# A change to a kernel

A Trainium2 kernel in raw Bass. Each change is traced through the code before it is run; then its result is given, and at the end why.

## The inputs

From the reference program:

~~~python
D_MODEL = 1024
BATCH = 1
SEQ = 256
DEPTH = 2
CHUNK = 64
N_MIXERS = 2
NORM_EPS = 1e-6
ATTN_HEADS = 16
ATTN_KV_HEADS = 4
ATTN_HEAD_DIM = 64
ATTN_GROUP = ATTN_HEADS // ATTN_KV_HEADS
ATTN_WINDOW = 128
WINDOW_CHUNKS = ATTN_WINDOW // CHUNK
ROPE_THETA = 10000.0
ATTN_IN_DIM = (ATTN_HEADS + 2 * ATTN_KV_HEADS) * ATTN_HEAD_DIM
HGRN_HEADS = 8
HGRN_KEY_DIM = D_MODEL // HGRN_HEADS
HGRN_VAL_DIM = D_MODEL // HGRN_HEADS
HGRN_IN_DIM = 4 * D_MODEL
PEER_HEADS = 8
PEER_N_KEYS = 128
PEER_N_EXPERTS = PEER_N_KEYS * PEER_N_KEYS
PEER_TOPK = 16
PEER_QUERY_DIM = 256
PEER_HALF = PEER_QUERY_DIM // 2
PEER_BLOCK = 128
N_ATTN_LAYERS = (DEPTH + N_MIXERS - 1) // N_MIXERS
N_HGRN_LAYERS = DEPTH // N_MIXERS
kernel_name = "hybrid_swa_hgrn2_peer_trunk"
_drawn_inputs = setup_inputs
def setup_inputs(seed: int = 0) -> dict:
    key = jax.random.key(seed)
    ks = jax.random.split(key, 16)
    f32 = jnp.float32
    nrm = lambda k, shape, scale: jax.random.normal(k, shape, f32) * scale
    return {
        'x': nrm(ks[0], (BATCH, SEQ, D_MODEL), 1.0),
        'mixer_norm': 1.0 + nrm(ks[1], (DEPTH, D_MODEL), 0.01),
        'attn_w_in': nrm(ks[2], (N_ATTN_LAYERS, D_MODEL, ATTN_IN_DIM), D_MODEL ** -0.5),
        'attn_sinks': nrm(ks[3], (N_ATTN_LAYERS, ATTN_HEADS), 0.5),
        'attn_w_out': nrm(ks[4], (N_ATTN_LAYERS, ATTN_HEADS * ATTN_HEAD_DIM, D_MODEL), (ATTN_HEADS * ATTN_HEAD_DIM) ** -0.5),
        'hgrn_w_in': nrm(ks[5], (N_HGRN_LAYERS, D_MODEL, HGRN_IN_DIM), D_MODEL ** -0.5),
        'hgrn_lb_raw': nrm(ks[6], (N_HGRN_LAYERS, HGRN_HEADS * HGRN_KEY_DIM), 0.5),
        'hgrn_out_norm': 1.0 + nrm(ks[7], (N_HGRN_LAYERS, HGRN_VAL_DIM), 0.01),
        'hgrn_w_out': nrm(ks[8], (N_HGRN_LAYERS, D_MODEL, D_MODEL), D_MODEL ** -0.5),
        'ffn_norm': 1.0 + nrm(ks[9], (DEPTH, D_MODEL), 0.01),
        'peer_w_q': nrm(ks[10], (DEPTH, D_MODEL, PEER_HEADS * PEER_QUERY_DIM), D_MODEL ** -0.5),
        'peer_sub_keys': nrm(ks[11], (DEPTH, PEER_HEADS, 2, PEER_N_KEYS, PEER_HALF), PEER_HALF ** -0.5),
        'peer_u': nrm(ks[12], (DEPTH, PEER_N_EXPERTS, D_MODEL), D_MODEL ** -0.5),
        'peer_v': nrm(ks[13], (DEPTH, PEER_N_EXPERTS, D_MODEL), D_MODEL ** -0.5),
        'final_norm': 1.0 + nrm(ks[14], (D_MODEL,), 0.01),
    }
def setup_inputs(seed=0):
    import zlib
    import numpy as np
    out = dict(_drawn_inputs(seed))
    spreads = {}
    factors = {'mixer_norm': 6.552,
     'attn_sinks': 8.0,
     'hgrn_out_norm': 42.442,
     'ffn_norm': 25.16,
     'peer_sub_keys': 2.669,
     'peer_u': 2.932,
     'final_norm': 33.047}
    for name, (base, spread) in spreads.items():
        noise = np.random.default_rng([zlib.crc32(name.encode()), seed]).standard_normal(out[name].shape)
        drawn = base * np.exp(spread * noise) if base else spread * noise
        out[name] = __import__('jax').numpy.asarray(drawn.astype(out[name].dtype))
    for name, factor in factors.items():
        out[name] = (out[name] * factor).astype(out[name].dtype)
    return out
~~~

## The kernel

This version passes the check below. Parts that the changes do not touch are left out, as marked.

~~~python
from contextlib import ExitStack
import numpy as np
import concourse.bass as bass
from concourse import mybir
F32 = mybir.dt.float32
U32 = mybir.dt.uint32
ALU = mybir.AluOpType
ACT = mybir.ActivationFunctionType
AX = mybir.AxisListType.X
P = 128
TILES = 2
D = 1024
KT = D // P
EPS = 1e-6
HALF = 512
ITERS = 4
GQ, HD = 4, 64
QK = (GQ + 1) * HD
AW = (GQ + 2) * HD
AIN = KT * AW
# ... lines 21 to 25 left out
PH, KEYS, TOPK = 8, 128, 16
# ... lines 27 to 29 left out
RING = 8
DIAGS = 4
PER = PH * TOPK
# ... lines 33 to 39 stand in the diff
ROUTE_PE = (103, 105, 0, 16, 40)
# ... lines 41 to 57 left out
    return ap.rearrange("p (n w) -> p n w", n=n)
# ... lines 59 to 65 stand in the diff
            return ctx.enter_context(nc.sbuf_tensor(name, shape, dtype))
        def ps(name, shape):
            return ctx.enter_context(nc.psum_tensor(name, shape, F32))
        def sem(name):
            return ctx.enter_context(nc.semaphore(name))
        ring = sb("ring", [P, RING * 2 * D])
        wmix = sb("wmix", [P, 2, 5 * D])
# ... lines 73 to 80 stand in the diff
        amask = sb("amask", [P, 128 + 192])
# ... lines 82 to 93 left out
        rstd = sb("rstd", [P, 1])
# ... lines 95 to 121 left out
        def part(words):
            at[0] += words
            assert at[0] <= MIX
            return mix[:, at[0] - words:at[0]]
        rot_c = part(QK)
        rot_s = part(QK)
# ... lines 128 to 134 stand in the diff
        pT = part(GQ * 2 * P)
# ... lines 136 to 157 left out
        acc = ps("acc", [P, D])
        y = ps("y", [P, D])
        rbank = ps("rbank", [P, HALF])
        ab = ps("ab", [P, 2, HALF])
# ... lines 162 to 172 stand in the diff
        slot_in = [sem(f"slot_in{k}") for k in range(RING)]
        out_done = sem("out_done")
# ... lines 175 to 184 stand in the diff
        a_o, a_on_ready, a_oT_ps, a_oT_ready = sem("a_o"), sem("a_on_ready"), sem("a_oT_ps"), sem("a_oT_ready")
        a_outproj = sem("a_outproj")
        h_proj, h_act, h_gs, h_odd = sem("h_proj"), sem("h_act"), sem("h_gs"), sem("h_odd")
        h_factors, h_score, h_scT = sem("h_factors"), sem("h_score"), sem("h_scT")
        h_o, h_sq, h_ims, h_rstd = sem("h_o"), sem("h_sq"), sem("h_ims"), sem("h_rstd")
        h_on_ready, h_oT_ps, h_oT_ready = sem("h_on_ready"), sem("h_oT_ps"), sem("h_oT_ready")
        h_outproj = sem("h_outproj")
        r_proj, r_qT, r_score, r_top = sem("r_proj"), sem("r_qT"), sem("r_score"), sem("r_top")
        r_done, r_gate, g_shift, g_exp = sem("r_done"), sem("r_gate"), sem("g_shift"), sem("g_exp")
        ROPE = ((cos_t[:], cos), (sin_t[:], sin))
        EARLY = ((amask[:], masks_attn), (sink_t[:], sinks.to_broadcast([P, 4 * GQ])))
        LATE = ((lbr[:], lb_raw), (iota16[:], iota_in.to_broadcast([P, TOPK])), (hmask[:], masks_hgrn),
                (ogain[:], out_gain.to_broadcast([P, P])))
# ... lines 198 to 206 stand in the diff
            return ring[:, k * 2 * D + D:(k + 1) * 2 * D]
        def own_tile(p):
            return p % 2
        def norm_at(p, tail):
            return 2 * p + 2 + tail
        def evacuations(p):
            return 2 * p + 1
        def banks0(g):
            return (ab[:, 0], ab[:, 1], cbank[:]) if g % 2 == 0 else (acc[:, 0:HALF], acc[:, HALF:D], rbank[:])
# ... lines 216 to 223 left out
        def unit_phase(p, unit):
            return p + 1 if unit < 2 else p
# ... lines 226 to 245 stand in the diff
            def load_hgrn_out(tile, i):
                n = tile * ITERS + i
# ... lines 248 to 261 stand in the diff
                    r = q - HEAD - HGRN_PERIOD * i
# ... lines 263 to 265 left out
                    to = (1, 0) if last else (tile, i + 1)
# ... lines 267 to 270 left out
                    elif r == 37:
                        load_hgrn_out(*to)
# ... lines 273 to 317 stand in the diff
                        hgrn_loads(p, q)
# ... lines 319 to 326 stand in the diff
        @block.gpsimd
        def _(pool):
# ... lines 329 to 339 stand in the diff
                    out=ring[:, k * 2 * D:(k + 1) * 2 * D], out_offset=None, in_=experts,
# ... lines 341 to 343 left out
        def _(act):
            link = InOrder(act, act_done)
            def copy(to, of, scale=1.0):
                return act.activation(to, of, ACT.Copy, scale=scale)
            def norm_squares(k, tile):
                act.activation(xn[:, tile], h[:, tile], ACT.Square, accum_out=ss[:]).then_inc(ss_ready, 1)
            def norm_sqrt(k):
                act.wait_ge(ims_ready, k + 1)
                act.activation(rstd[:], ims[:], ACT.Sqrt).then_inc(rstd_ready, 1)
# ... lines 353 to 355 left out
            def norm_xT(k, side):
                act.wait_ge(xT_ps, 2 * k + 1)
                copy(xTs[:, side, 0:4], ab[:, 0].rearrange("p (k t) -> p k t", k=4)).then_inc(xT_act, 1)
# ... lines 359 to 364 left out
            def v0(g):
                act.wait_ge(a_proj, g + 1)
                copy(vA[:, g], banks0(g)[0][:, QK:AW]).then_inc(a_v, 1)
            def qk0(g):
                act.wait_ge(a_qkT_ps, g + 1)
                copy(kA[:, g], banks0(g)[1][:, 2 * P:3 * P])
                copy(qkT[:, g % 2], banks0(g)[1][:, 0:3 * P]).then_inc(a_qkT, 1)
            def exp0(g):
                side = sm[:, g % 2 * HALF:(g % 2 + 1) * HALF]
                exps(g, P, lambda c: bands(side, GQ)[:, c], lambda c: bands(side, GQ)[:, c])
            def pT0(g):
                act.wait_ge(a_pT_ps, g + 1)
                copy(pT[:, g % 2 * HALF:(g % 2 + 1) * HALF], banks0(g)[1]).then_inc(a_pT_act, 1)
# ... lines 378 to 389 stand in the diff
                    w = 192
                    if i == 0:
                        act.wait_ge(cleared, 1)
                    exps(n, w, lambda g: bands(sm[:, 0:GQ * w], GQ)[:, g], lambda g: bands(prob, GQ)[:, g, 2 * P - w:2 * P])
                elif r == 17:
                    act.wait_ge(a_pT_ps, ITERS + 2 * i + 1)
                    copy(pT[:, 0:HALF], ab[:, 1]).then_inc(a_pT_act, 1)
                elif r == 22:
                    act.wait_ge(a_oT_ps, n + 1)
                    copy(a_oT[:, n % 2], cbank[:, 256:512]).then_inc(a_oT_ready, 1)
            def hgrn(tile, i, r):
# ... lines 401 to 421 left out
                elif r == 32:
                    act.wait_ge(h_oT_ps, n + 1)
                    copy(h_oT, cbank[:, 0:256]).then_inc(h_oT_ready, 1)
            def route_copy(p, unit):
# ... lines 426 to 428 left out
                copy(rqT[:, cols], bands(rbank_of(u)[:], RHC)[:, cols]).then_inc(r_qT, 1)
# ... lines 430 to 434 left out
            def foreground(n):
# ... lines 436 to 443 left out
                    act.wait_ge(slots_free, n - DIAGS + 1)
# ... lines 445 to 460 stand in the diff
                for unit in range(2, UNITS):
# ... lines 462 to 465 left out
                if p == 3:
# ... lines 467 to 473 stand in the diff
                    act.wait_ge(h_ready, evacuations(p) + 1)
# ... lines 475 to 479 left out
                for unit in range(2):
                    if q == ROUTE_PE[unit] + 2:
                        route_copy(p, unit)
# ... lines 483 to 495 stand in the diff
            exp0(0)
# ... lines 497 to 510 left out
            pT0(3)
# ... lines 512 to 524 stand in the diff
                    foreground(p * PER + q)
                    beside(p, q)
            act.wait_ge(h_ready, evacuations(PHASES) - 1)
# ... lines 528 to 530 left out
        def _(dve):
            link = InOrder(dve, dve_done)
            def norm_ims(k):
# ... lines 534 to 550 stand in the diff
                dve.tensor_tensor(bands(rot_c, GQ + 1), qk, c.broadcast_to([P, GQ + 1, HD]), ALU.mult)
                dve.tensor_tensor(bands(rot_s, GQ + 1)[:, :, 0:32], qk[:, :, 32:64], sn[:, :, 0:32].broadcast_to(heads), ALU.mult)
                link(dve.tensor_tensor(bands(rot_s, GQ + 1)[:, :, 32:64], qk[:, :, 0:32], sn[:, :, 32:64].broadcast_to(heads), ALU.mult))
            def rotated(n):
                to = rqk[:, n % 2]
                dve.tensor_tensor(to[:, 0:QK], rot_c, rot_s, ALU.add)
                dve.tensor_tensor(to[:, QK:QK + HD], rot_c[:, QK - HD:QK], rot_s[:, QK - HD:QK], ALU.add).then_inc(a_rope, 1)
            def shifts(n, i, source):
# ... lines 559 to 563 left out
                dve.tensor_scalar(nm[:, g2], mxs[:, g2], -1.0, None, ALU.mult).then_inc(a_nm, 1)
# ... lines 565 to 569 left out
            def weigh(n, bank):
                dve.wait_ge(a_o, n + 1)
                dve.tensor_tensor(bands(a_on[:, n % 2], GQ), bands(bank[:, 0:GQ * HD], GQ),
                                  rden[:, n % 2].unsqueeze(2).broadcast_to([P, GQ, HD]), ALU.mult).then_inc(a_on_ready, 1)
# ... lines 574 to 576 left out
            def mask0(g):
                dve.wait_ge(a_score, g + 1)
                side = bands(sm[:, g % 2 * HALF:(g % 2 + 1) * HALF], GQ)
# ... lines 580 to 584 left out
            def attention(i, r):
# ... lines 586 to 592 stand in the diff
                    dve.wait_ge(a_score, n + 1)
                    for half, bank in ((0, ab[:, 1]), (1, cbank[:])):
                        last = dve.scalar_tensor_tensor(
                            bands(sm[:, 0:GQ * w], GQ)[:, half:GQ:2], bands(bank[:, 0:2 * w], 2),
                            HD ** -0.5, amask[:, 128:320].unsqueeze(1).broadcast_to([P, 2, w]), ALU.mult, ALU.add)
                    link(last)
                elif r == 14:
                    shifts(n, i, bands(sm[:, 0:GQ * w], GQ))
                elif r == 16:
                    denominators(n)
                elif r == 18:
                    dve.wait_ge(a_pT_ps, ITERS + 2 * i + 2)
                    dve.tensor_copy(pT[:, HALF:D], cbank[:]).then_inc(a_pT_dve, 1)
                elif r == 20:
                    weigh(n, cbank[:])
            def produce(level):
                to = kq[:, level % 2]
                if level == 1:
                    dve.tensor_tensor(to[:, 2 * P:4 * P], hq, pre, ALU.mult).then_inc(h_factors, 1)
                else:
                    dve.tensor_tensor(to, hkq, sufpre, ALU.mult).then_inc(h_factors, 1)
# ... lines 614 to 621 left out
            def consume(tile, i, level):
                dve.wait_ge(h_score, levels_before(tile, i) + level + 1)
                side = (cbank[:], ab[:, 1])[level % 2][:, 0:256]
# ... lines 625 to 664 left out
            def top(u, c):
                if c == scored(u).start:
                    dve.wait_ge(r_score, u + 1)
                source = rbank_of(u)[:, c * KEYS:(c + 1) * KEYS]
# ... lines 669 to 709 left out
            def compare(u):
# ... lines 711 to 714 left out
                to, shape = grid_of(u)
                link(dve.tensor_tensor(to, cabf[:, hs].rearrange("p h c k -> p (h c k)").unsqueeze(2).broadcast_to(shape),
                                       iota16[:].unsqueeze(1).broadcast_to(shape), ALU.is_equal))
            def pick(u):
                cs = scored(u)
                to = picks[:, cs].rearrange("p c (k a) -> p c k a", a=TOPK)
                link(dve.tensor_tensor(to, to, sif[:, cs].unsqueeze(2).broadcast_to([P, cs.stop - cs.start, TOPK, TOPK]), ALU.mult))
            def choose(u):
                hs = heads_of(u)
                p, count = u // UNITS, hs.stop - hs.start
                to, _ = grid_of(u)
# ... lines 726 to 730 left out
            def gates(u):
# ... lines 732 to 737 left out
                dve.tensor_tensor(gate[:, own_tile(p), here].rearrange("p (h k) -> p h k", k=TOPK), ge[:, hs],
                                  ginv[:, hs].unsqueeze(2).broadcast_to([P, count, TOPK]), ALU.mult).then_inc(r_gate, count)
# ... lines 740 to 756 left out
            def route_head(u, t):
# ... lines 758 to 768 left out
                    choose(u)
# ... lines 770 to 776 stand in the diff
            def beside(p, q):
                tile = 1 - own_tile(p)
# ... lines 779 to 790 stand in the diff
                    dve.wait_ge(lb_exp, 1)
# ... lines 792 to 794 left out
                    dve.tensor_scalar(one_lb[:], lb[:], -1.0, 1.0, ALU.mult, ALU.add).then_inc(lb_ready, 1)
# ... lines 796 to 798 left out
                if p == 3:
# ... lines 800 to 806 stand in the diff
                    if p == 0:
                        dve.wait_ge(a_outproj, 2 * ITERS)
                    else:
                        dve.wait_ge(h_outproj, p * ITERS)
                    add_up(tile, y[:])
                    if p == 0:
                        link(dve.memset(scT, 0.0))
# ... lines 814 to 830 stand in the diff
            denominators(0)
# ... lines 832 to 841 left out
            denominators(3)
# ... lines 843 to 851 stand in the diff
            for t in range(6):
# ... lines 853 to 859 left out
                    beside(p, q)
# ... lines 861 to 879 stand in the diff
                pe.wait_ge(a_rope, n + 1)
# ... lines 881 to 883 left out
            def project_out(n, c, j, w):
                last = nc.tensor.matmul(y[:, j * HALF:(j + 1) * HALF], a_oT[:, n % 2, c * P:(c + 1) * P],
                                        w[:, c * D + j * HALF:c * D + (j + 1) * HALF], start=n % ITERS == 0 and c == 0, stop=True,
                                        skip_group_check=True)
# ... lines 888 to 899 stand in the diff
                transpose_qk(g, banks0(g)[1])
# ... lines 901 to 909 left out
            def pt0(g):
                pe.wait_ge(a_exp, g + 1)
                side = sm[:, g % 2 * HALF:(g % 2 + 1) * HALF]
# ... lines 913 to 926 left out
            def out0(g):
                pe.wait_ge(a_oT_ready, g + 1)
                pe.wait_ge(wout0_in[g], 16)
                for c in range(2):
                    for j in range(2):
                        project_out(g, c, j, wout0(g))
# ... lines 933 to 948 stand in the diff
                    for g in range(GQ):
# ... lines 950 to 952 left out
                        at_ = g // 2 * w
# ... lines 954 to 956 left out
                elif r in (16, 17):
                    pe.wait_ge(a_exp, n + 1)
                    bank = (ab[:, 1], cbank)[r - 16]
                    for g in range(2 * (r - 16), 2 * (r - 16) + 2):
                        for b in range(2):
                            to = (g % 2 * 2 + b) * P
                            last = nc.tensor.transpose(bank[:, to:to + P], prob[:, (g * 2 + b) * P:(g * 2 + b + 1) * P], ident[:])
                    last.then_inc(a_pT_ps, 1)
                elif r == 19:
                    pe.wait_ge(a_pT_act, n + 1)
                    pe.wait_ge(a_pT_dve, i + 1)
# ... lines 968 to 982 stand in the diff
                    pe.wait_ge(whgrn_in[j], 16 * (n + 1))
# ... lines 984 to 991 left out
                else:
                    ks = (range(0, 3), range(3, 6), range(6, 8))[s - 4]
# ... lines 994 to 997 left out
            def scores(tile, i, level):
                pe.wait_ge(h_factors, levels_before(tile, i) + level + 1)
                if level == 1:
                    pe.wait_ge(h_gs, tile * ITERS + i + 1)
# ... lines 1002 to 1007 left out
            def hgrn(tile, i, r):
# ... lines 1009 to 1015 left out
                elif r == 26:
# ... lines 1017 to 1020 left out
                    for j in range(HH):
                        own = slice(j * P, (j + 1) * P)
                        to = cbank[:, 256 + j * P:256 + (j + 1) * P]
# ... lines 1024 to 1046 left out
                if c == scored(u).stop - 1 and ks[-1] == KT - 1:
                    last.then_inc(r_proj, 1)
# ... lines 1049 to 1058 stand in the diff
                pe.wait_ge(r_qT, u + 1)
                cs = scored(u)
                for c in range(cs.start, cs.stop):
                    last = nc.tensor.matmul(rbank_of(u)[:, c * KEYS:(c + 1) * KEYS], rqT[:, c],
# ... lines 1063 to 1069 stand in the diff
                for j in range(2):
                    last = nc.tensor.matmul(acc[:, j * HALF:(j + 1) * HALF], diag[:, n % DIAGS], v_rows(k)[:, j * HALF:(j + 1) * HALF],
                                            start=n % PER == 0, stop=True, skip_group_check=True)
# ... lines 1073 to 1084 stand in the diff
                        route_begin(u)
# ... lines 1086 to 1089 left out
                if p == 3:
# ... lines 1091 to 1101 stand in the diff
                        route_begin(u)
                    if 0 <= s < 2:
                        route_project(u, 2 * unit + s, range(KT))
# ... lines 1105 to 1119 stand in the diff
            s0(0)
# ... lines 1121 to 1142 left out
            out0(2)
# ... lines 1144 to 1158 stand in the diff
                        foreground(p * PER + q - 1)
                    beside(p, q)
            foreground(PHASES * PER - 1)
def shape_constants():
# ... lines 1163 to 1166 left out
    cos = np.concatenate([c, c], 1).reshape(TILES, P, HD).transpose(1, 0, 2)
    sin = np.concatenate([-s, s], 1).reshape(TILES, P, HD).transpose(1, 0, 2)
# ... lines 1169 to 1182 left out
def lay_out(a):
# ... lines 1184 to 1187 left out
    attn_in = np.stack([rows_by_partition(np.concatenate(
        [q[:, g * 256:(g + 1) * 256], k[:, g * 64:(g + 1) * 64], v[:, g * 64:(g + 1) * 64]], 1)).reshape(P, -1) for g in range(4)])
    attn_out = a["attn_w_out"][0].reshape(4, 2, P, D).transpose(0, 2, 1, 3).reshape(4, P, 2 * D)
# ... lines 1191 to 1193 left out
    wq = a["peer_w_q"].reshape(2, KT, P, ITERS, RHC, P).transpose(0, 3, 2, 1, 4, 5).reshape(2 * ITERS, P, -1)
# ... lines 1195 to 1207 stand in the diff
    from concourse.bass_utils import run_bass_kernel_spmd
# ... lines 1209 to 1216 left out
~~~

## The check

Each version is built for the chip and then run in the instruction-level simulator with its race detector on. The run must end, and the outputs must be finite and agree with the reference within bounds. A version can fail by a data race, a semaphore race, a deadlock, NaN or inf, wrong values, a read of memory that it has not written, or a refusal by the build. The simulator fills memory that was never written with NaN and refuses most reads of bytes that still belong to an earlier tile.

## Change 1, to the kernel above

~~~diff
--- before.py
+++ after.py
@@ -33,7 +33,8 @@
 PHASES = 4
 LOWEST = -3.4e38
 HEAD = 8
-ATTN_PERIOD = 20
+ATTN_HEAD = -6
+ATTN_PERIOD = 16
 HGRN_PERIOD = 17
 MIXED = 96
 UNITS = 5
@@ -59,7 +60,7 @@
 def levels_before(tile, i):
     per = LEVELS + 1
     return i * per if tile == 0 else ITERS * per + i * (per + 1)
-def trunk(nc, x, cos, sin, masks_attn, masks_hgrn, ident_in, iota_in, gains, sinks, lb_raw, out_gain,
+def trunk(nc, x, cos, sin, masks_attn, masks_hgrn, ident_in, iota_in, gains, mixer_gain, sinks, lb_raw, out_gain,
           attn_in, attn_out, hgrn_in, hgrn_out, route_w, experts, out):
     with ExitStack() as ctx:
         def sb(name, shape, dtype=F32):
@@ -73,8 +74,9 @@
         wroute = sb("wroute", [P, (KT + 1) * RHC * P])
         h = sb("h", [P, TILES, D])
         xn = sb("xn", [P, TILES, D])
-        xTs = sb("xTs", [P, 2, KT, P])
-        gain = sb("gain", [P, 2, D])
+        xTs = sb("xTs", [P, 3, KT, P])
+        gain = sb("gain", [P, D])
+        gainT = sb("gainT", [P, 2, KT])
         ident = sb("ident", [P, P])
         cos_t = sb("cos_t", [P, TILES, HD])
         sin_t = sb("sin_t", [P, TILES, HD])
@@ -128,7 +130,6 @@
         rqk = bands(part(2 * (QK + HD)), 2)
         qkT = bands(part(2 * 3 * P), 2)
         vA = bands(part(ITERS * HD), ITERS)
-        v_cur = part(HD)
         kA = bands(part(ITERS * P), ITERS)
         sm = part(2 * HALF)
         prob = part(GQ * 2 * P)
@@ -162,11 +163,9 @@
         cbank = ps("cbank", [P, HALF])
         x0_in, x1_in, ident_sem = sem("x0_in"), sem("x1_in"), sem("ident_sem")
         rope_in, early_in, late_in = sem("rope_in"), sem("early_in"), sem("late_in")
-        gain_in = [sem("gain_in0"), sem("gain_in1")]
+        gain_in, gainT_in = sem("gain_in"), sem("gainT_in")
         wattn0_in = [sem(f"wattn0_in{g}") for g in range(ITERS)]
         wout0_in = [sem(f"wout0_in{g}") for g in range(ITERS)]
-        wattn_in = [sem("wattn_in0"), sem("wattn_in1")]
-        wout_in = [sem("wout_in0"), sem("wout_in1")]
         whgrn_in = [sem("whgrn_in0"), sem("whgrn_in1")]
         whgrn_out_in = sem("whgrn_out_in")
         wroute_in = sem("wroute_in")
@@ -175,10 +174,11 @@
         dve_done, act_done = sem("dve_done"), sem("act_done")
         h_ready, ss_ready, ims_ready, rstd_ready = sem("h_ready"), sem("ss_ready"), sem("ims_ready"), sem("rstd_ready")
         norm_done = sem("norm_done")
-        xT_ps, xT_act, xT_dve = sem("xT_ps"), sem("xT_act"), sem("xT_dve")
+        xT_ps, xT_act, xT_dve, xT_mix = sem("xT_ps"), sem("xT_act"), sem("xT_dve"), sem("xT_mix")
         lb_zero, lb_exp, lb_ready = sem("lb_zero"), sem("lb_exp"), sem("lb_ready")
         cleared, warm_ready = sem("cleared"), sem("warm_ready")
         dots_ready, diag_ready, slots_free = sem("dots_ready"), sem("diag_ready"), sem("slots_free")
+        a_stash = sem("a_stash")
         a_proj, a_v, a_rope, a_qkT_ps, a_qkT = sem("a_proj"), sem("a_v"), sem("a_rope"), sem("a_qkT_ps"), sem("a_qkT")
         a_score, a_nm, a_exp = sem("a_score"), sem("a_nm"), sem("a_exp")
         a_pT_ps, a_pT_act, a_pT_dve = sem("a_pT_ps"), sem("a_pT_act"), sem("a_pT_dve")
@@ -198,9 +198,17 @@
         def win0(g):
             return ring[:, g * AIN:(g + 1) * AIN]
         def wout0(g):
-            if g < 2:
-                return ring[:, 4 * AIN + g * 2 * D:4 * AIN + (g + 1) * 2 * D]
-            return wmix[:, 1, (g - 2) * 2 * D:(g - 1) * 2 * D]
+            return wmix[:, g // 2, g % 2 * 2 * D:(g % 2 + 1) * 2 * D]
+        def stash(g):
+            return wmix[:, g // 2, 4 * D + g % 2 * AW:4 * D + (g % 2 + 1) * AW]
+        def slot_of(n):
+            return (n + 6) % RING
+        def pair_at(p, at_):
+            return at_ if p % 2 == 0 else (3, 0, 1, 2)[at_]
+        def route_loads(p, at_):
+            return 7 * (p // 2) + (at_ + 1 if p % 2 == 0 else 4 + at_)
+        def ring_groups(k):
+            return (1, 2, 2, 3, 4, 4)[k]
         def u_rows(k):
             return ring[:, k * 2 * D:k * 2 * D + D]
         def v_rows(k):
@@ -226,20 +234,10 @@
         block = ctx.enter_context(nc.Block())
         @block.sync
         def _(sp):
-            def load_attn_in(i):
-                if i == 1:
-                    sp.wait_ge(a_outproj, ITERS)
-                elif i >= 2:
-                    sp.wait_ge(a_proj, ITERS + i - 1)
-                sp.dma_start(wmix[:, i % 2, 0:AIN], attn_in[i]).then_inc(wattn_in[i % 2], 16)
-            def load_attn_out(i):
-                if i >= 2:
-                    sp.wait_ge(a_outproj, ITERS + i - 1)
-                sp.dma_start(wmix[:, i % 2, AIN:5 * D], attn_out[i]).then_inc(wout_in[i % 2], 16)
             def load_hgrn_in(tile, i, j):
                 n = (tile * ITERS + i) * 2 + j
                 if n < 2:
-                    sp.wait_ge(a_outproj, 2 * ITERS - 1 + j)
+                    sp.wait_ge(a_outproj, ITERS + 2 + 2 * j)
                 else:
                     sp.wait_ge(h_proj, n - 1)
                 sp.dma_start(wmix[:, j, 0:HIN], hgrn_in[i * 2 + j]).then_inc(whgrn_in[j], 16)
@@ -248,14 +246,14 @@
                 if n > 0:
                     sp.wait_ge(h_outproj, n)
                 sp.dma_start(wmix[:, :, HIN:5 * D], hgrn_out[i]).then_inc(whgrn_out_in, 16)
-            def load_route(p, pair):
-                if p or pair:
-                    sp.wait_ge(r_score, p * UNITS + (0, 2, 3, 4)[pair])
-                sp.dma_start(wroute[:], route_w[(p // 2) * ITERS + pair]).then_inc(wroute_in, 16)
-            def load_gain(slot, row, after):
+            def load_route(p, at_):
+                if p or at_:
+                    sp.wait_ge(r_score, p * UNITS + (0, 2, 3, 4)[at_])
+                sp.dma_start(wroute[:], route_w[(p // 2) * ITERS + pair_at(p, at_)]).then_inc(wroute_in, 16)
+            def load_gain(row, after):
                 if after:
                     sp.wait_ge(norm_done, after)
-                sp.dma_start(gain[:, slot], gains[row:row + 1].to_broadcast([P, D])).then_inc(gain_in[slot], 16)
+                sp.dma_start(gain[:], gains[row:row + 1].to_broadcast([P, D])).then_inc(gain_in, 16)
             def hgrn_loads(p, q):
                 tile = 1 - own_tile(p)
                 for i in range(ITERS):
@@ -273,45 +271,38 @@
             sp.dma_start(h[:, 0], x[0]).then_inc(x0_in, 16)
             for to, of in ROPE:
                 sp.dma_start(to, of).then_inc(rope_in, 16)
-            load_gain(0, 0, 0)
-            sp.dma_start(win0(0), attn_in[0]).then_inc(wattn0_in[0], 16)
+            half = AIN // 2
+            sp.dma_start(win0(0)[:, 0:half], attn_in[0][:, 0:half]).then_inc(wattn0_in[0], 16)
+            sp.dma_start(win0(0)[:, half:AIN], attn_in[0][:, half:AIN]).then_inc(wattn0_in[0], 16)
+            sp.dma_start(h[:, 1], x[1]).then_inc(x1_in, 16)
+            sp.wait_ge(x0_in, 16)
             sp.dma_start(win0(1), attn_in[1]).then_inc(wattn0_in[1], 16)
+            sp.wait_ge(wattn0_in[0], 32)
             sp.dma_start(win0(2), attn_in[2]).then_inc(wattn0_in[2], 16)
-            sp.dma_start(wout0(0), attn_out[0]).then_inc(wout0_in[0], 16)
+            sp.wait_ge(wattn0_in[1], 16)
             sp.dma_start(win0(3), attn_in[3]).then_inc(wattn0_in[3], 16)
-            for g in range(1, ITERS):
+            sp.wait_ge(wattn0_in[2], 16)
+            for g in range(ITERS):
                 sp.dma_start(wout0(g), attn_out[g]).then_inc(wout0_in[g], 16)
-            load_gain(1, 2, 0)
             load_route(0, 0)
-            sp.dma_start(h[:, 1], x[1]).then_inc(x1_in, 16)
+            load_gain(2, 0)
             for to, of in LATE:
                 sp.dma_start(to, of).then_inc(late_in, 16)
-            load_attn_in(0)
-            load_attn_out(0)
-            load_attn_in(1)
-            load_attn_out(1)
             load_route(0, 1)
             for p in range(PHASES):
                 for q in range(PER):
-                    if q == 5 and p in (0, 2):
-                        load_gain(0, (1, 0, 4)[p], norm_at(p, 0) + 1)
                     if q == 10:
                         load_route(p, 2)
                     elif q == 26:
                         load_route(p, 3)
-                    elif q == 50 and p < 3:
+                    elif q == 50 and p == 1:
                         load_route(p + 1, 0)
                     elif q == 109 and p < 3:
                         load_route(p + 1, 1)
                     if p == 0:
-                        for i in (2, 3):
-                            if q == HEAD + ATTN_PERIOD * (i - 2) + 8:
-                                load_attn_in(i)
-                            elif q == HEAD + ATTN_PERIOD * (i - 2) + 27:
-                                load_attn_out(i)
-                        if q == 75:
+                        if q == 37:
                             load_hgrn_in(0, 0, 0)
-                        elif q == 96:
+                        elif q == 69:
                             load_hgrn_in(0, 0, 1)
                             load_hgrn_out(0, 0)
                     elif p < 3:
@@ -319,8 +310,8 @@
                     if p == 3 and q == 5:
                         sp.wait_ge(norm_done, norm_at(3, 0) + 1)
                         sp.dma_start(out[0], xn[:, 0]).then_inc(out_done, 16)
-                    if q == 100 and p == 0:
-                        load_gain(1, 3, norm_at(0, 1) + 1)
+                    if q == 100 and p in (0, 2):
+                        load_gain((3, 0, 4)[p], norm_at(p, 1) + 1)
             sp.wait_ge(norm_done, norm_at(3, 1) + 1)
             sp.dma_start(out[1], xn[:, 1]).then_inc(out_done, 16)
             sp.wait_ge(out_done, 16 * TILES)
@@ -329,11 +320,11 @@
             pool.memset(warm[:], 1.0).then_inc(warm_ready, 1)
             pool.memset(prob, 0.0).then_inc(cleared, 1)
             for n in range(PHASES * PER):
-                tile, q, k = own_tile(n // PER), n % PER, n % RING
+                tile, q, k = own_tile(n // PER), n % PER, slot_of(n)
                 if n % TOPK == 0:
                     pool.wait_ge(r_done, n // TOPK + 1)
-                if n == 0:
-                    pool.wait_ge(a_outproj, ITERS)
+                if n < RING and k < 6:
+                    pool.wait_ge(a_proj, ITERS + ring_groups(k))
                 if n >= RING:
                     pool.wait_ge(slots_free, n - RING + 1)
                 pool.indirect_dma_start(
@@ -378,12 +369,12 @@
             def oT0(g):
                 act.wait_ge(a_oT_ps, g + 1)
                 copy(a_oT[:, g % 2], banks0(g)[2][:, 256:512]).then_inc(a_oT_ready, 1)
+            def stash_qkv(g):
+                act.wait_ge(a_proj, ITERS + g + 1)
+                copy(stash(g), acc[:, g % 2 * HALF:g % 2 * HALF + AW]).then_inc(a_stash, 1)
             def attention(i, r):
                 n = ITERS + i
-                if r == 8:
-                    act.wait_ge(a_proj, n + 1)
-                    copy(v_cur, ab[:, 0, QK:AW]).then_inc(a_v, 1)
-                elif r == 11:
+                if r == 11:
                     act.wait_ge(a_qkT_ps, n + 1)
                     copy(qkT[:, n % 2], ab[:, 1, 0:3 * P]).then_inc(a_qkT, 1)
                 elif r == 15:
@@ -445,16 +436,11 @@
                 copy(diag[:, n % DIAGS], ident[:], scale=coef[:, k:k + 1]).then_inc(diag_ready, 1)
             def beside(p, q):
                 tile = 1 - own_tile(p)
-                if q == 2:
-                    if p:
-                        act.wait_ge(h_ready, evacuations(p))
-                    else:
-                        act.wait_ge(x1_in, 16)
+                if q == 2 and p:
+                    act.wait_ge(h_ready, evacuations(p))
                     norm_squares(norm_at(p, 0), tile)
-                elif q == 3:
+                elif q == 3 and p:
                     norm_sqrt(norm_at(p, 0))
-                elif q == 6 and p < 3:
-                    norm_xT(norm_at(p, 0), 0)
                 elif q == 91 and p == 0:
                     act.wait_ge(lb_zero, 1)
                     act.activation(lbe[:], lbp[:], ACT.Exp).then_inc(lb_exp, 1)
@@ -467,7 +453,7 @@
                     return
                 for i in range(ITERS):
                     if p == 0:
-                        attention(i, q - HEAD - ATTN_PERIOD * i)
+                        attention(i, q - ATTN_HEAD - ATTN_PERIOD * i)
                     else:
                         hgrn(tile, i, q - HEAD - HGRN_PERIOD * i)
                 if q == MIXED + 1:
@@ -483,13 +469,16 @@
                     elif q == ROUTE_EXP[unit]:
                         route_exp(p, unit)
             act.dma_start(ident[:], ident_in).then_inc(ident_sem, 16)
+            act.dma_start(gainT[:], mixer_gain).then_inc(gainT_in, 16)
             for to, of in EARLY:
                 act.dma_start(to, of).then_inc(early_in, 16)
             warm_table(0)
             act.wait_ge(x0_in, 16)
             norm_squares(0, 0)
             norm_sqrt(0)
-            norm_xT(0, 0)
+            act.wait_ge(x1_in, 16)
+            norm_squares(1, 1)
+            norm_sqrt(1)
             v0(0)
             qk0(0)
             v0(1)
@@ -512,13 +501,16 @@
             warm_table(1)
             oT0(3)
             act.wait_ge(h_ready, 1)
-            norm_squares(1, 0)
-            norm_sqrt(1)
-            norm_xT(1, 1)
+            norm_squares(2, 0)
+            norm_sqrt(2)
+            norm_xT(2, 1)
             for unit in range(2):
                 route_copy(-1, unit)
+            stash_qkv(0)
             for unit in range(2):
                 route_exp(-1, unit)
+            for g in range(1, ITERS):
+                stash_qkv(g)
             for p in range(PHASES):
                 link.restart()
                 for q in range(PER):
@@ -534,17 +526,28 @@
                 dve.wait_ge(ss_ready, k + 1)
                 link(dve.tensor_scalar(ms[:], ss[:], 1.0 / D, EPS, ALU.mult, ALU.add))
                 dve.reciprocal(ims[:], ms[:]).then_inc(ims_ready, 1)
-            def norm_scale(k, tile, slot, loads):
-                dve.wait_ge(gain_in[slot], 16 * loads)
+            def norm_scale(k, tile, loads):
+                dve.wait_ge(gain_in, 16 * loads)
                 dve.wait_ge(rstd_ready, k + 1)
-                dve.scalar_tensor_tensor(xn[:, tile], h[:, tile], rstd[:], gain[:, slot], ALU.mult, ALU.mult).then_inc(norm_done, 1)
+                dve.scalar_tensor_tensor(xn[:, tile], h[:, tile], rstd[:], gain[:], ALU.mult, ALU.mult).then_inc(norm_done, 1)
+            def norm_plain(k, tile):
+                dve.wait_ge(rstd_ready, k + 1)
+                dve.tensor_scalar(xn[:, tile], h[:, tile], rstd[:], None, ALU.mult).then_inc(norm_done, 1)
+            def gained(k, side, layer, half, source):
+                dve.wait_ge(xT_ps, 2 * k + half + 1)
+                ks = slice(4 * half, 4 * half + 4)
+                dve.tensor_tensor(xTs[:, side, ks], source.rearrange("p (k t) -> p k t", k=4),
+                                  gainT[:, layer, ks].unsqueeze(2).broadcast_to([P, 4, P]), ALU.mult).then_inc(xT_mix, 1)
             def norm_xT(k, side):
                 dve.wait_ge(xT_ps, 2 * k + 2)
                 dve.tensor_copy(xTs[:, side, 4:8], ab[:, 1].rearrange("p (k t) -> p k t", k=4)).then_inc(xT_dve, 1)
             def add_up(tile, bank):
                 dve.tensor_tensor(h[:, tile], h[:, tile], bank, ALU.add).then_inc(h_ready, 1)
             def rotate(n, tile, bank):
-                dve.wait_ge(a_v, n + 1)
+                if tile == 0:
+                    dve.wait_ge(a_v, n + 1)
+                else:
+                    dve.wait_ge(a_stash, n - ITERS + 1)
                 qk = bands(bank[:, 0:QK], GQ + 1)
                 heads = [P, GQ + 1, HD // 2]
                 c, sn = cos_t[:, tile].unsqueeze(1), sin_t[:, tile].unsqueeze(1)
@@ -586,7 +589,7 @@
                 n = ITERS + i
                 w = 192
                 if r == 8:
-                    rotate(n, 1, ab[:, 0])
+                    rotate(n, 1, stash(i))
                 elif r == 9:
                     rotated(n)
                 elif r == 13:
@@ -770,7 +773,7 @@
                 else:
                     gates(u)
             def foreground(n):
-                tile, k = own_tile(n // PER), n % RING
+                tile, k = own_tile(n // PER), slot_of(n)
                 dve.wait_ge(slot_in[k], 16 * (n // RING + 1))
                 dve.tensor_tensor_reduce(out=u_rows(k), in0=u_rows(k), in1=xn[:, tile], scale=1.0, scalar=0.0,
                                          op0=ALU.mult, op1=ALU.add, accum_out=dots[:, n % TOPK:n % TOPK + 1]).then_inc(dots_ready, 1)
@@ -779,12 +782,14 @@
                 if q == 1 and p:
                     dve.wait_ge(slots_free, p * PER)
                     add_up(tile, acc[:])
-                elif q == 3:
+                elif q == 3 and p:
                     norm_ims(norm_at(p, 0))
-                elif q == 4:
-                    norm_scale(norm_at(p, 0), tile, 0, (1, 2, 2, 3)[p])
-                elif q == 7 and p < 3:
-                    norm_xT(norm_at(p, 0), 0)
+                elif q == 4 and p == 3:
+                    norm_scale(norm_at(p, 0), tile, 3)
+                elif q == 4 and p:
+                    norm_plain(norm_at(p, 0), tile)
+                elif q in (6, 7) and p in (1, 2):
+                    gained(norm_at(p, 0), 0, 1, q - 6, ab[:, q - 6])
                 if p == 0 and q == 90:
                     dve.tensor_tensor(lbp[:], lbr[:], lbr[:], ALU.subtract).then_inc(lb_zero, 1)
                 elif p == 0 and q == 92:
@@ -800,7 +805,7 @@
                     return
                 for i in range(ITERS):
                     if p == 0:
-                        attention(i, q - HEAD - ATTN_PERIOD * i)
+                        attention(i, q - ATTN_HEAD - ATTN_PERIOD * i)
                     else:
                         hgrn(tile, i, q - HEAD - HGRN_PERIOD * i)
                 if q == MIXED:
@@ -814,17 +819,23 @@
                 elif q == MIXED + 2:
                     norm_ims(norm_at(p, 1))
                 elif q == MIXED + 3:
-                    norm_scale(norm_at(p, 1), tile, 1, (1, 2, 2)[p])
+                    norm_scale(norm_at(p, 1), tile, (1, 2, 2)[p])
                 elif q == MIXED + 6:
                     norm_xT(norm_at(p, 1), 1)
                 for unit in range(2):
                     if q in HEAD_DVE[unit]:
                         route_head((p + 1) * UNITS + unit, HEAD_DVE[unit].index(q))
             norm_ims(0)
-            norm_scale(0, 0, 0, 1)
-            norm_xT(0, 0)
+            norm_plain(0, 0)
+            dve.wait_ge(gainT_in, 16)
+            gained(0, 0, 0, 0, ab[:, 0])
+            gained(0, 0, 0, 1, ab[:, 1])
+            norm_ims(1)
+            norm_plain(1, 1)
             dve.wait_ge(rope_in, 16 * len(ROPE))
             rope0(0)
+            gained(1, 2, 0, 0, y[:, 0:HALF])
+            gained(1, 2, 0, 1, y[:, HALF:D])
             dve.wait_ge(early_in, 16 * len(EARLY))
             mask0(0)
             rope0(1)
@@ -843,9 +854,9 @@
             weigh(3, banks0(3)[2])
             dve.wait_ge(a_outproj, ITERS)
             add_up(0, y[:])
-            norm_ims(1)
-            norm_scale(1, 0, 1, 1)
-            norm_xT(1, 1)
+            norm_ims(2)
+            norm_scale(2, 0, 1)
+            norm_xT(2, 1)
             dve.wait_ge(late_in, 16 * len(LATE))
             for t in range(6):
                 route_head(0, t)
@@ -861,19 +872,19 @@
             dve.wait_ge(slots_free, PHASES * PER)
             add_up(1, acc[:])
             norm_ims(norm_at(3, 1))
-            norm_scale(norm_at(3, 1), 1, 0, 3)
+            norm_scale(norm_at(3, 1), 1, 3)
         @block.tensor
         def _(pe):
-            def transposes(k, tile, half):
+            def transposes(k, tile, half, to):
                 if half == 0:
                     pe.wait_ge(norm_done, k + 1)
                 for c in range(4):
                     at_ = (half * 4 + c) * P
-                    last = nc.tensor.transpose(ab[:, half, c * P:(c + 1) * P], xn[:, tile, at_:at_ + P], ident[:])
+                    last = nc.tensor.transpose(to[:, c * P:(c + 1) * P], xn[:, tile, at_:at_ + P], ident[:])
                 last.then_inc(xT_ps, 1)
-            def project_qkv(to, w, ks):
+            def project_qkv(to, side, w, ks):
                 for k in ks:
-                    last = nc.tensor.matmul(to[:, 0:AW], xTs[:, 0, k], w[:, k * AW:(k + 1) * AW], start=k == 0, stop=k == KT - 1)
+                    last = nc.tensor.matmul(to[:, 0:AW], xTs[:, side, k], w[:, k * AW:(k + 1) * AW], start=k == 0, stop=k == KT - 1)
                 if ks[-1] == KT - 1:
                     last.then_inc(a_proj, 1)
             def transpose_qk(n, bank):
@@ -888,12 +899,23 @@
                 if c == 1 and j == 1:
                     last.then_inc(a_outproj, 1)
             def p0(g, part_):
-                if part_ == 0:
+                if g == 0:
+                    pe.wait_ge(xT_mix, part_ + 1)
+                    pe.wait_ge(wattn0_in[0], 16 * (part_ + 1))
+                elif part_ == 0:
                     pe.wait_ge(wattn0_in[g], 16)
                     if g >= 2:
                         pe.wait_ge(a_v, g - 1)
                         pe.wait_ge(a_rope, g - 1)
-                project_qkv(banks0(g)[0], win0(g), range(part_ * 4, part_ * 4 + 4))
+                project_qkv(banks0(g)[0], 0, win0(g), range(part_ * 4, part_ * 4 + 4))
+            def ahead(g, ks):
+                if ks[0] == 0:
+                    if g == 0:
+                        pe.wait_ge(xT_mix, 4)
+                        pe.wait_ge(a_rope, ITERS)
+                    elif g >= 2:
+                        pe.wait_ge(a_stash, g - 1)
+                project_qkv(acc[:, g % 2 * HALF:(g % 2 + 1) * HALF], 2, win0(g), ks)
             def t0(g):
                 if g >= 2:
                     pe.wait_ge(a_pT_act, g - 1)
@@ -933,16 +955,7 @@
             def attention(i, r):
                 n = ITERS + i
                 w = 192
-                if 0 <= r < KT:
-                    if r == 0:
-                        pe.wait_ge(wattn_in[i % 2], 16 * (i // 2 + 1))
-                        if i > 0:
-                            pe.wait_ge(a_v, n)
-                            pe.wait_ge(a_rope, n)
-                    project_qkv(ab[:, 0], wmix[:, i % 2, 0:AIN], range(r, r + 1))
-                elif r == 10:
-                    if i == 0:
-                        pe.wait_ge(xT_dve, norm_at(0, 0) + 1)
+                if r == 10:
                     transpose_qk(n, ab[:, 1])
                 elif r == 12:
                     pe.wait_ge(a_qkT, n + 1)
@@ -968,15 +981,14 @@
                     for g in range(GQ):
                         to = cbank[:, g * HD:(g + 1) * HD]
                         nc.tensor.matmul(to, pT[:, g * 2 * P:(g * 2 + 1) * P], vA[:, i], start=True, stop=False)
-                        last = nc.tensor.matmul(to, pT[:, (g * 2 + 1) * P:(g * 2 + 2) * P], v_cur, start=False, stop=True)
+                        last = nc.tensor.matmul(to, pT[:, (g * 2 + 1) * P:(g * 2 + 2) * P], stash(i)[:, QK:AW], start=False, stop=True)
                     last.then_inc(a_o, 1)
                 elif r == 21:
                     ot(n, cbank)
                 elif 23 <= r < 27:
                     if r == 23:
                         pe.wait_ge(a_oT_ready, n + 1)
-                        pe.wait_ge(wout_in[i % 2], 16 * (i // 2 + 1))
-                    project_out(n, (r - 23) // 2, (r - 23) % 2, wmix[:, i % 2, AIN:5 * D])
+                    project_out(n, (r - 23) // 2, (r - 23) % 2, wout0(i))
             def project(n, j, s):
                 w = wmix[:, j, 0:HIN].rearrange("p (k c) -> p k c", k=KT)
                 if s == 0:
@@ -1049,10 +1061,10 @@
             def route_begin(u):
                 p, unit = u // UNITS, u % UNITS
                 if unit != 1:
-                    pe.wait_ge(wroute_in, 16 * (4 * p + max(unit - 1, 0) + 1))
+                    pe.wait_ge(wroute_in, 16 * route_loads(p, max(unit - 1, 0)))
                 if unit == 0:
-                    pe.wait_ge(xT_act, norm_at(p - 1, 1) + 1)
-                    pe.wait_ge(xT_dve, norm_at(p - 1, 1) + 1)
+                    pe.wait_ge(xT_act, p + 1)
+                    pe.wait_ge(xT_dve, p + 1)
                 if u > 0 and unit != 1:
                     pe.wait_ge(r_top, u)
             def route_scores(u):
@@ -1063,7 +1075,7 @@
                                             wroute[:, (KT * RHC + c) * P:(KT * RHC + c + 1) * P], start=True, stop=True)
                 last.then_inc(r_score, 1)
             def foreground(n):
-                p, k = n // PER, n % RING
+                p, k = n // PER, slot_of(n)
                 pe.wait_ge(diag_ready, n + 1)
                 if n % PER == 0 and p:
                     pe.wait_ge(h_ready, evacuations(p))
@@ -1073,12 +1085,11 @@
                 last.then_inc(slots_free, 1)
             def beside(p, q):
                 tile = 1 - own_tile(p)
-                if p < 3:
+                if p in (1, 2):
                     if q in (5, 6):
-                        transposes(norm_at(p, 0), tile, q - 5)
+                        transposes(norm_at(p, 0), tile, q - 5, ab[:, q - 5])
                     elif q == HEAD:
-                        pe.wait_ge(xT_act, norm_at(p, 0) + 1)
-                        pe.wait_ge(xT_dve, norm_at(p, 0) + 1)
+                        pe.wait_ge(xT_mix, 2 * p + 4)
                 for unit in range(2, UNITS):
                     u, s = p * UNITS + unit, q - ROUTE_PE[unit]
                     if s == 0:
@@ -1091,11 +1102,11 @@
                     return
                 for i in range(ITERS):
                     if p == 0:
-                        attention(i, q - HEAD - ATTN_PERIOD * i)
+                        attention(i, q - ATTN_HEAD - ATTN_PERIOD * i)
                     else:
                         hgrn(tile, i, q - HEAD - HGRN_PERIOD * i)
                 if q in (MIXED + 4, MIXED + 5):
-                    transposes(norm_at(p, 1), tile, q - MIXED - 4)
+                    transposes(norm_at(p, 1), tile, q - MIXED - 4, ab[:, q - MIXED - 4])
                 for unit in range(2):
                     u, s = (p + 1) * UNITS + unit, q - ROUTE_PE[unit]
                     if s == 0:
@@ -1105,15 +1116,16 @@
                     elif q == ROUTE_SCORE[unit]:
                         route_scores(u)
             pe.wait_ge(cleared, 1)
-            for _ in range(4):
+            for _ in range(7):
                 nc.tensor.matmul(rbank[:], prob[:, 0:P], prob[:, 0:HALF], start=True, stop=True)
             pe.wait_ge(ident_sem, 16)
-            transposes(0, 0, 0)
-            transposes(0, 0, 1)
-            pe.wait_ge(xT_act, 1)
-            pe.wait_ge(xT_dve, 1)
+            transposes(0, 0, 0, ab[:, 0])
+            transposes(0, 0, 1, ab[:, 1])
             p0(0, 0)
+            pe.wait_ge(xT_mix, 2)
             p0(0, 1)
+            transposes(1, 1, 0, y[:, 0:HALF])
+            transposes(1, 1, 1, y[:, HALF:D])
             p0(1, 0)
             t0(0)
             p0(1, 1)
@@ -1144,15 +1156,19 @@
             o0(3)
             ot(3, banks0(3)[2])
             out0(3)
-            transposes(1, 0, 0)
-            transposes(1, 0, 1)
+            ahead(0, range(0, 6))
+            transposes(2, 0, 0, ab[:, 0])
+            transposes(2, 0, 1, ab[:, 1])
             route_begin(0)
             for c in range(2):
                 route_project(0, c, range(KT))
             route_scores(0)
             for c in range(2, 4):
                 route_project(1, c, range(KT))
+            ahead(0, range(6, KT))
             route_scores(1)
+            for g in range(1, ITERS):
+                ahead(g, range(KT))
             for p in range(PHASES):
                 for q in range(PER):
                     if p or q:
@@ -1195,13 +1211,14 @@
     keys = a["peer_sub_keys"].reshape(2, ITERS, RHC, KEYS, P).transpose(0, 1, 4, 2, 3).reshape(2 * ITERS, P, -1)
     return {
         "x": a["x"].reshape(TILES, P, D),
+        "mixer_gain": a["mixer_norm"].reshape(2, KT, P).transpose(2, 0, 1),
         "gains": np.concatenate([a["mixer_norm"], a["ffn_norm"], a["final_norm"][None]]),
         "sinks": a["attn_sinks"], "lb_raw": a["hgrn_lb_raw"][0].reshape(8, P).T, "out_gain": a["hgrn_out_norm"],
         "attn_in": attn_in, "attn_out": attn_out, "hgrn_in": hgrn_in, "hgrn_out": hgrn_out,
         "route_w": np.concatenate([wq, keys], 2),
         "experts": np.concatenate([a["peer_u"], a["peer_v"]], 2).reshape(2 * EXPERTS, 2 * D),
     }
-_ORDER = ["x", "cos", "sin", "masks_attn", "masks_hgrn", "ident_in", "iota_in", "gains", "sinks", "lb_raw", "out_gain",
+_ORDER = ["x", "cos", "sin", "masks_attn", "masks_hgrn", "ident_in", "iota_in", "gains", "mixer_gain", "sinks", "lb_raw", "out_gain",
           "attn_in", "attn_out", "hgrn_in", "hgrn_out", "route_w", "experts"]
 def kernel(**inputs):
     import concourse.bacc as bacc
~~~

### Trace

1. The diff, in order.
 - Constants: `ATTN_HEAD = -6`, `ATTN_PERIOD = 16`.
 - Buffers: `xTs` gets a third side, `gain` loses a slot, `gainT` is new, `v_cur` goes. Semaphores: `gainT_in`, `xT_mix`, `a_stash` are new; `wattn_in`, `wout_in` go.
 - Addresses: `wout0`, `stash`, `slot_of`, `pair_at`, `route_loads`, `ring_groups`.
 - SP: attention reloads go; `win0(0)` loads as two halves; route and gain loads are recounted.
 - Pool: rotated slots and per-slot waits.
 - ACT, DVE: mixer norm without gain, `gained`, `stash_qkv`, rotation from `stash`.
 - PE: `transposes` takes a target, `ahead` projects tile 1 early, waits are recounted. Host: `mixer_gain`.

2. Do `stash` and `wout0` collide in `wmix`? A side has 5120 words. `wout0` covers 0:2048 and 2048:4096; `stash` covers 4096:4480 and 4480:4864. They are disjoint. `load_hgrn_in(0,0,0)` waits `a_outproj` 4+2 = 6, after tile 1's groups 0 and 1 finished with side 0. The j=1 load waits 8, and `load_hgrn_out(0, 0)` stands behind it on SP, so even bytes over `stash` are written after the last group. HIN's own definition is left out, but a split at 4096 (4·1024·1024/4/2/128 = 4096 for a half group) fits the `HIN:5 * D` slice. Closed by `a_outproj`.

3. Does the expert ring overwrite `win0`? The four groups fill 4·3072 = 12288 words, which is slots 0 to 5. n=0 and 1 take slots 6 and 7, now held by nothing. n=2 takes slot 0 and waits `a_proj` 5. Slot 1 (2048:4096) touches groups 0 and 1 and waits 6; slot 3 (6144:8192) waits 7; slots 4 and 5 wait 8. n=8 returns to slot 6 after `slots_free` 1, and DVE expects `slot_in[6]` at 32. The last, n=511, takes slot 5. All counts agree.

4. Norm counts. k=0 is tile 0's mixer, 1 tile 1's mixer, 2 tile 0's ffn, 3 = `norm_at(0,1)`, 4 = `norm_at(1,0)`, up to 9. `rstd` for k=1 is written after `ims_ready` 2, which DVE raises after `norm_plain(0, 0)`, so the earlier reader is done. `gain` holds row 2 for k=2 and 3, row 3 (after `norm_done` 4) for k=5 and 7, row 4 (after 8) for k=8 and 9; the DVE loads 1,1,2,2,3,3 match.

5. `xT_ps` rises 1,2 for k=0, 3,4 for k=1, 5,6 for k=2; `gained` waits 2k+half+1 and ACT waits 2k+1, which match. `xT_mix` reaches 4 before the phases, 6 in p=1, 8 in p=2; PE waits `2 * p + 4`. `xT_act` and `xT_dve` rise once per ffn transpose before layer routing: 1, 2, 3, 4 if counted through p=2, and `route_begin` asks p+1. Good.

6. PSUM. `p0(0,0)` writes `ab[:,0]`, which DVE's first `gained` reads; `xT_mix` 1 covers that, and 2 covers `ab[:,1]`. Tile 1's transposes go to `y`; `out0(0)` is reached only through `weigh(0)` on DVE, behind both `gained(1, ...)`. `ahead(0)` writes `acc[:,0:512]` after `a_rope` 4 and after PE's own `out0(3)`. `ahead(2)` and `ahead(3)` wait `a_stash` 1 and 2. `foreground(0)` starts `acc` after a `diag_ready` raised by ACT behind all four stashes; the Trainium skill states ACT's queue is strict FIFO.

7. Could the shorter attention period clash? i=0 reaches r=8 at q=2; i=1 reaches r=10 at q=20, when i=0 is at r=26. The write to `ab[:,1]` there comes after PE's r=19 wait on `a_pT_act`. Scores at i=1 r=12 wait `a_qkT`, raised by ACT after its copy of `cbank` at r=22. i=3 ends at q=68. `MIXED` is 96. No clash shows.

8. Routing. Loads go (0,0)=1 to (0,3)=4, then p=1 reuses pair 3 at load 4 and takes 5, 6, 7; p=2 starts at 8, p=3 at 11 to 14. `load_route(2, 0)` waits `r_score` 10. The rotated pair order changes only which head sits in which unit, keys and queries alike. Consistent.

9. Mixer gain. `reshape(2, KT, P).transpose(2, 0, 1)` gives [p, layer, k], and `xTs[p, k, t]` is feature k·128+p. Broadcast along tokens is right. `gainT` is waited for before its first read. One PSUM input per instruction is legal. SBUF grows by 16 words.

10. Startup loads. SP issues, back to back with no wait between,
 `sp.dma_start(win0(0)[:, 0:half], ...).then_inc(wattn0_in[0], 16)` and
 `sp.dma_start(win0(0)[:, half:AIN], ...).then_inc(wattn0_in[0], 16)`.
 PE in `p0(0, 0)` does `pe.wait_ge(wattn0_in[0], 16 * (part_ + 1))`, so 16, then reads k=0..3, words 0:1536, the first half. Which increments can make 16? The second DMA also brings 16 to the same semaphore. Does shared issue on SP order them? The Trainium skill's DMA page says completion is not FIFO per issuing engine, and that with two DMAs in flight on one semaphore a wait for the first count can pass before the first has landed. So engine completions of the second half may make up the 16.

11. Is another wait covering the first half? `pe.wait_ge(xT_mix, 1)` concerns activations only; `x0_in` concerns another DMA. SP's `wait_ge(wattn0_in[0], 32)` comes later and guards only `win0(2)`. Part 1's wait for 32 is whole, but part 0's is not. Other shared counters differ: `rope_in`, `early_in`, `late_in` are awaited in full, and `wroute_in`, `gain_in`, `slot_in` have a consumer wait between successive loads. This partial wait stands unguarded.

12. Deadlock: `ahead(3)` needs `a_stash` 2, behind ACT's `route_exp(-1, ...)`, whose DVE inputs need `r_score` 2, issued on PE before `ahead(1)`. No cycle.

13. Forecast. Buffers, banks and other counts hold up. The one fault is the wait for 16 on `wattn0_in[0]` with two DMAs in flight, a wait that different increments can meet; it is met at the very first projection and should be reported as a semaphore race. The doubt is whether the detector takes two DMAs of one queue as ordered.

Verdict before the run: it fails with a semaphore race (chance of passing: 27 in 100).

### Result

The version failed with a semaphore race.

~~~text
SemaphoreRace: PE (I-9570) waits for semaphore $108 wattn0_in0 >= 16, which can be met by SP (I-55) (incremented it to 16) and also by SP (I-56) (incremented it to 32): on hardware the wait may pass after either.
~~~

## Trying a fix

Step 10 found it: semaphore $108 is `wattn0_in[0]`, PE (I-9570) is part 0's wait for 16, and SP (I-55) and SP (I-56) are the two half loads. Each half needs its own counter, and SP's wait for 32 must become a wait on both.

~~~diff
--- before.py
+++ after.py
@@ -166,4 +166,5 @@
         gain_in, gainT_in = sem("gain_in"), sem("gainT_in")
         wattn0_in = [sem(f"wattn0_in{g}") for g in range(ITERS)]
+        wattn0_rest = sem("wattn0_rest")
         wout0_in = [sem(f"wout0_in{g}") for g in range(ITERS)]
         whgrn_in = [sem("whgrn_in0"), sem("whgrn_in1")]
@@ -274,9 +275,10 @@
             half = AIN // 2
             sp.dma_start(win0(0)[:, 0:half], attn_in[0][:, 0:half]).then_inc(wattn0_in[0], 16)
-            sp.dma_start(win0(0)[:, half:AIN], attn_in[0][:, half:AIN]).then_inc(wattn0_in[0], 16)
+            sp.dma_start(win0(0)[:, half:AIN], attn_in[0][:, half:AIN]).then_inc(wattn0_rest, 16)
             sp.dma_start(h[:, 1], x[1]).then_inc(x1_in, 16)
             sp.wait_ge(x0_in, 16)
             sp.dma_start(win0(1), attn_in[1]).then_inc(wattn0_in[1], 16)
-            sp.wait_ge(wattn0_in[0], 32)
+            sp.wait_ge(wattn0_in[0], 16)
+            sp.wait_ge(wattn0_rest, 16)
             sp.dma_start(win0(2), attn_in[2]).then_inc(wattn0_in[2], 16)
             sp.wait_ge(wattn0_in[1], 16)
@@ -902,5 +904,5 @@
                 if g == 0:
                     pe.wait_ge(xT_mix, part_ + 1)
-                    pe.wait_ge(wattn0_in[0], 16 * (part_ + 1))
+                    pe.wait_ge((wattn0_in[0], wattn0_rest)[part_], 16)
                 elif part_ == 0:
                     pe.wait_ge(wattn0_in[g], 16)
~~~

Each half load now has one counter that nothing else raises, so 16 on it means that this half has landed. PE takes both waits before `ahead(0, ...)` reads the whole group, and SP still holds `win0(2)` behind both halves. The change frees more semaphores than it adds, so one more likely fits. The main risk is a later fault that the early stop hid, in the expert ring or the shorter attention period; the printed counts and bank reuses show none. Chance of passing: 77 in 100.

The patched version passed the check.

The pass bears the cause out, and the patch cures the race: both half loads, the early first projection and SP's pacing stay. One claim is too strong: "SP's wait for 32 must become a wait on both". It had to change, as 32 can no longer be reached, but `win0(2)` overlaps neither half, so the wait only paces SP. That hunk was not tested alone, and the patched version was not run on a chip.

## Why change 1 failed

The message says that the wait for 16 may pass after either DMA. The Trainium skill's DMA page gives the reason: early engine completions of a second DMA in flight can fill the count that a wait for the first expects. Before the change one DMA loaded each group, and `wattn0_in[g]` took a single 16. A chip could be harmed: the page reports stale partitions read in this pattern. On this kernel that is not run.

The trace in hindsight. The verdict was right. Step 10 decided it by asking which increments can make 16, and step 11 ruled out another wait covering the first half; both hold. Recounts agree: words 0:1536 are four slices of 384; `ring_groups` gives waits 5, 6, 6, 7, 8, 8; `route_loads` gives 11 to 14 for p=3; gain loads are 1, 1, 2, 2, 3, 3; group 3's last output projection falls at q=68. Step 13's doubt is settled: the checker does not take these two DMAs of one queue as ordered. Step 2 rested partly on `HIN`, whose definition is left out. The patched version leaves the lines cleared in steps 2 to 9 unchanged, and it passed.

To carry over. When two DMAs in flight together raise one semaphore, whether or not they are parts of one load, check every wait on it below their full total: increments of the second DMA can help to meet a wait meant for the first.
